# A change to a kernel

A Trainium2 kernel in raw Bass for eight cores. Each change is traced through the code before it is run; then its result is given, and at the end why.

## The inputs

From the reference program:

~~~python
D_MODEL = 1024
BATCH = 8
SEQ = 2048
DEPTH = 1
CHUNK = 64
D_PLE = 256
D_A = 512
H_A = 4
DK_A = D_A // H_A
DV_A = D_A // H_A
D_B = 512
H_B = 4
DK_B = (D_B // 2) // H_B
DV_B = D_B // H_B
GLA_RANK = 16
GLA_TAU = 16
NORM_EPS = 1e-6
IN_WIDTHS = (D_A, D_A, D_A, D_A,
             H_B * DK_B, H_B * DK_B, D_B, D_B,
             GLA_RANK,
             D_MODEL, D_MODEL)
D_IN = 4 * D_A + 2 * H_B * DK_B + 2 * D_B + GLA_RANK + 2 * D_MODEL
def setup_inputs(seed: int = 0) -> dict:
    key = jax.random.key(seed)
    ks = jax.random.split(key, 18)
    f32 = jnp.float32
    nrm = lambda k, shape, s: jax.random.normal(k, shape, f32) * s
    return {
        "x": nrm(ks[0], (BATCH, SEQ, D_MODEL), 1.0),
        "p": nrm(ks[1], (DEPTH, BATCH, SEQ, D_PLE), 1.0),
        "w_in": nrm(ks[2], (DEPTH, D_MODEL, D_IN), D_MODEL ** -0.5),
        "lb_logits": nrm(ks[3], (DEPTH + 1, D_A), 0.5),
        "w_gla_up": nrm(ks[4], (DEPTH, GLA_RANK, H_B * DK_B), GLA_RANK ** -0.5),
        "b_gla": nrm(ks[5], (DEPTH, H_B * DK_B), 0.1),
        "norm_pre": 1.0 + nrm(ks[6], (DEPTH, D_MODEL), 0.02),
        "norm_post": 1.0 + nrm(ks[7], (DEPTH, D_MODEL), 0.02),
        "head_norm_a": 1.0 + nrm(ks[8], (DEPTH, D_A), 0.02),
        "head_norm_b": 1.0 + nrm(ks[9], (DEPTH, D_B), 0.02),
        "w_branch_a": nrm(ks[10], (DEPTH, D_A, D_MODEL), D_A ** -0.5),
        "w_branch_b": nrm(ks[11], (DEPTH, D_B, D_MODEL), D_B ** -0.5),
        "w_out": nrm(ks[12], (DEPTH, D_MODEL, D_MODEL), D_MODEL ** -0.5),
        "w_ple": nrm(ks[13], (DEPTH, D_PLE, D_MODEL), D_PLE ** -0.5),
        "w_ple_gate": nrm(ks[14], (DEPTH, D_MODEL, D_MODEL), D_MODEL ** -0.5),
        "norm_ple": 1.0 + nrm(ks[15], (DEPTH, D_MODEL), 0.02),
    }
~~~

## The kernel

This version passes the check below. Parts that the changes do not touch are left out, as marked.

~~~python
import contextlib
import math
import numpy as np
import concourse.bass as bass
import concourse.mybir as mybir
from concourse.alu_op_type import AluOpType as ALU
from concourse.bass_utils import run_bass_kernel_spmd
F32 = mybir.dt.float32
BF16 = mybir.dt.bfloat16
AF = mybir.ActivationFunctionType
T = 2048
D = 1024
# ... lines 13 to 19 left out
def build_nc():
# ... lines 21 to 41 left out
    with contextlib.ExitStack() as st:
        banks = [st.enter_context(nc.psum_tensor("bank%d" % i, [128, 512], F32)) for i in range(8)]
        def sem(name):
            return st.enter_context(nc.semaphore(name))
        def bankf(i):
            return banks[i][:]
# ... lines 48 to 52 left out
        def at(name, off, shape, dt):
            n = 1
            for s in shape:
                n *= s
            v = nc.alloc_sbuf_tensor_at(name, [128, n], dt, offset=base + off).ap()
            if len(shape) == 2:
                v = v.rearrange("p (a b) -> p a b", a=shape[0])
            elif len(shape) == 3:
                v = v.rearrange("p (a b c) -> p a b c", a=shape[0], b=shape[1])
            return v
        HT, BX, BY, OA, OB, GY, W1, W2, W3, WA, CO = (
            0, 32768, 65536, 90368, 106752, 123136, 139520, 155904, 172288, 197888, 206080)
        hT = [at("hT%d" % s, HT + 8192 * s, [8, 512], BF16) for s in range(4)]
# ... lines 66 to 72 stand in the diff
        WBqk = at("WBqk", BY + 8192, [4, 8 * 128], BF16).rearrange("p a (k c) -> p a k c", k=8)
        WBq, WBk = WBqk[:, 0:2], WBqk[:, 2:4]
        WBg = at("WBg", BY + 16384, [4, 8, 128], BF16)
        Wza = at("Wza", BX, [8, 8, 128], BF16)
# ... lines 77 to 79 left out
        qs, tf, lf, cE = [[at("%s%d" % (n, i), (W1, W1 + 8192, OA, OA + 8192)[i] + 2048 * m, [512], F32)
                           for i in range(4)] for m, n in enumerate(("qs", "tf", "lf", "cE"))]
        qT = [at("qT%d" % i, W2 + 8192 * i, [4, 512], BF16) for i in range(2)]
        kT = [at("kT%d" % i, W2 + 8192 * i + 4096, [4, 512], BF16) for i in range(2)]
        vb, smk, U = [[at("%s%d" % (n, i), W3 + 2048 * m + 1024 * i, [4, 128], BF16) for i in range(2)]
# ... lines 85 to 93 left out
        aT = at("aT", W3 + 24576, [512], BF16)
# ... lines 95 to 128 left out
        ones = at("ones", CO + 2816, [128], BF16)
        wup = at("wup", CO + 3072, [256], BF16)
# ... lines 131 to 139 left out
        hna2, nbgl, lbd, lbt, c0, c1, lnc1, epsc, onec, nhalf, qbA, qbB = [
# ... lines 141 to 143 left out
        WBa = at("WBa", so, [8, 32], BF16)
# ... lines 145 to 149 left out
        d_ident, d_wup, d_mc, d_m01, d_vecs = [sem("d_" + n) for n in ("ident", "wup", "mc", "m01", "vecs")]
        d_x = [[sem("d_x%d%d" % (s, c)) for c in range(4)] for s in range(4)]
        d_wq, d_wf, d_wgt = [[sem("d_%s%d" % (n, i)) for i in range(2)] for n in ("wq", "wf", "wgt")]
        d_wv = sem("d_wv")
        d_wbqk, d_wbg, d_wbv, d_wba = [sem("d_wb" + n) for n in ("qk", "g", "v", "a")]
        d_wza, d_wzb, d_wout, d_wg = [[sem("d_%s%d" % (n, i)) for i in range(2)] for n in ("wza", "wzb", "wout", "wg")]
        d_stg = [sem("d_stg%d" % i) for i in range(2)]
        d_wple, d_gpost, d_gple = sem("d_wple"), sem("d_gpost"), sem("d_gple")
        d_pT = [sem("d_pT%d" % i) for i in range(2)]
        d_xc = [sem("d_xc%d" % i) for i in range(2)]
        d_xl = [sem("d_xl%d" % i) for i in range(4)]
        v_x1 = sem("v_x1")
        d_kt = [sem("d_kt%d" % i) for i in range(2)]
        d_x1T = [sem("d_x1T%d" % i) for i in range(2)]
# ... lines 164 to 170 stand in the diff
            sem(n) for n in ("a_q", "a_f", "a_aT", "a_ez", "a_ln", "a_E", "a_N", "a_dec", "a_g")]
        g_qz = sem("g_qz")
        v_sc, v_kT, v_cs, v_d, v_qT, v_rr, v_dl = [sem(n) for n in ("v_sc", "v_kT", "v_cs", "v_d", "v_qT", "v_rr", "v_dl")]
        p_v, p_sc, p_o, p_st, p_ss = [sem(n) for n in ("p_v", "p_sc", "p_o", "p_st", "p_ss")]
        v_v, v_smk, v_G, v_u = [sem(n) for n in ("v_v", "v_smk", "v_G", "v_u")]
        a_sq, a_rl, a_rs, g_U, g_oT, g_wab = [sem(n) for n in ("a_sq", "a_rl", "a_rs", "g_U", "g_oT", "g_wab")]
        p_za, p_zb, p_oa, p_ob, a_za, a_zb, v_ya, v_yb, g_yp = [
            sem(n) for n in ("p_za", "p_zb", "p_oa", "p_ob", "a_za", "a_zb", "v_ya", "v_yb", "g_yp")]
        p_y, a_ysq, v_ym, g_yr, v_yn, g_x1, a_x1b, p_xtr, a_x1T = [
            sem(n) for n in ("p_y", "a_ysq", "v_ym", "g_yr", "v_yn", "g_x1", "a_x1b", "p_xtr", "a_x1T")]
        p_e, a_esq, v_em, g_er, v_en, p_gt, a_gt, v_ge, v_out = [
            sem(n) for n in ("p_e", "a_esq", "v_em", "g_er", "v_en", "p_gt", "a_gt", "v_ge", "v_out")]
# ... lines 183 to 188 left out
        def _(sp):
# ... lines 190 to 220 left out
            for p in range(14):
                hh = p + 2
                s, i = divmod(hh, 2)
                j0 = first_block(hh)
# ... lines 225 to 270 left out
        def _(pool):
# ... lines 272 to 297 left out
            def o_normed(G):
                S, tt = divmod(G, 4)
                pool.wait_ge(a_rs, G + 1)
                pool.wait_ge(v_u, G + 1)
                if G >= 24:
                    pool.wait_ge(g_wab, 8)
                pool.tensor_tensor(out=oT[S][:, :, tt * 128:(tt + 1) * 128], in0=u[G % 4], in1=rstd[G % 2],
                                   op=ALU.mult).then_inc(g_oT, 1)
            def scaled_rows(k):
# ... lines 307 to 314 left out
                pool.tensor_scalar(out=o_, in0=stage[k % 2], scalar1=sc, scalar2=0.0, op0=ALU.mult,
                                   op1=ALU.add).then_inc(g_wab, 1)
            def summed(n):
# ... lines 318 to 322 left out
                elif s == 1:
                    pool.wait_ge(v_u, 32)
                else:
                    pool.wait_ge(p_y, 8 * (s - 1))
                pool.tensor_tensor(out=ypT[s % 2][:, fb, :], in0=ta[n % 2], in1=tb[n % 2], op=ALU.add).then_inc(g_yp, 1)
            pool.wait_ge(d_x[1][1], 16)
            for h in range(2):
# ... lines 330 to 335 stand in the diff
                s, i = divmod(hh, 2)
                j0 = first_block(hh)
                if p == 4:
                    pool.wait_ge(v_hT, 32)
                    pool.dma_start(out=WBa.rearrange("p a b -> p (a b)"), in_=wB_d[:, 12288:12544]).then_inc(d_wba, 16)
                    pool.dma_start(out=WBqk.rearrange("p a b c -> p (a b c)"), in_=wB_d[:, 4096:8192]).then_inc(d_wbqk, 16)
                    pool.dma_start(out=WBg.rearrange("p a b c -> p (a b c)"), in_=wB_d[:, 8192:12288]).then_inc(d_wbg, 16)
# ... lines 343 to 346 left out
                if p == 8:
                    pool.wait_ge(p_v, 16)
                    for h in range(2):
                        pool.dma_start(out=Wza[:, 4 * h:4 * h + 4].rearrange("p a b c -> p (a b c)"),
# ... lines 351 to 361 stand in the diff
            for p in (14, 15):
# ... lines 363 to 368 stand in the diff
                        pool.dma_start(out=Wout[:, 4 * h:4 * h + 4].rearrange("p a b -> p (a b)"),
                                       in_=wout_d[:, 4096 * h:4096 * (h + 1)]).then_inc(d_wout[h], 16)
                    pool.wait_ge(p_o, 28)
                    pool.dma_start(out=Wg[:, 0:4].rearrange("p a b -> p (a b)"), in_=wg_d[:, 0:4096]).then_inc(d_wg[0], 16)
                o_normed(G0 - 2)
                o_normed(G0 - 1)
                summed(n0)
                state_in(G1)
                summed(n0 + 1)
                summed(n0 + 2)
                if p == 14:
                    state_in(G1 + 1)
# ... lines 381 to 398 left out
            for t in range(12):
# ... lines 400 to 408 left out
                if early_e(t) is not None:
# ... lines 410 to 416 left out
        def _(act):
            def x_squares(s, ks):
                for k in ks:
                    if k % 2 == 0:
                        act.wait_ge(d_x[s][k // 2], 16)
# ... lines 422 to 446 stand in the diff
            def decays_A(j, e, b):
                act.wait_ge(v_d, j + 1)
                act.wait_ge(v_cs, j + 1)
                act.activation(out=cE[e], in_=lf[e], func=AF.Exp, bias=qbA[:, 0:1]).then_inc(a_E, 1)
                act.wait_ge(a_E, j + 1)
                act.activation(out=lf[e], in_=lf[e], func=AF.Exp, scale=-1.0, bias=lnc1[:, b:b + 1]).then_inc(a_N, 1)
            def low_rank(s, bank):
                act.wait_ge(p_a, s - 3)
                if s >= 5:
                    act.wait_ge(p_z, 2 * (s - 4))
                act.activation(out=aT, in_=bankf(bank), func=AF.Copy).then_inc(a_aT, 1)
            def q_k_B(j, bq, bk):
                act.wait_ge(p_q, j + 1)
                act.wait_ge(v_qT, j)
                act.activation(out=qs[0], in_=bankf(bq), func=AF.Copy).then_inc(a_q, 1)
# ... lines 462 to 475 left out
            def tile_decays(s):
                nb = 4 if s < 4 else 2
                f = 1 if s % 4 == 0 else 0
                act.wait_ge(v_dl, s + 1)
                if s >= 2:
                    act.wait_ge(v_G, 4 * (s - 1))
                    act.wait_ge(g_U, u_index(4 * (s - 1) - 1))
                act.activation(out=dec[s % 2][:, 0:nb, f:4], in_=dl[s % 2][:, 0:nb, f:4], func=AF.Exp,
                               scale=1.0 if s < 4 else -1.0 / 16).then_inc(a_dec, 1)
            def out_gate(gb, bank):
                s, h = divmod(gb, 4)
                act.wait_ge(p_g, gb + 1)
                if s >= 2:
                    act.wait_ge(v_u, 4 * (s - 1))
                act.activation(out=Gt[s % 2][:, h, :], in_=bankf(bank), func=AF.Silu).then_inc(a_g, 1)
            def o_squares(G):
                act.wait_ge(v_u, G + 1)
                if G >= 2:
                    act.wait_ge(p_ss, G - 1)
                act.activation(out=sqo[G % 2], in_=bankf(5), func=AF.Square).then_inc(a_sq, 1)
            def o_log(G):
                act.wait_ge(p_ss, G + 1)
                if G >= 2:
                    act.wait_ge(g_oT, G - 1)
                act.activation(out=rstd[G % 2], in_=bank4(7), func=AF.Ln, scale=1.0 / 128, bias=epsc[:, 0:1]).then_inc(a_rl, 1)
            def o_rstd(G):
                act.wait_ge(a_rl, G + 1)
                act.activation(out=rstd[G % 2], in_=rstd[G % 2], func=AF.Exp, scale=-0.5).then_inc(a_rs, 1)
            act.wait_ge(v_lbd, 1)
            act.activation(out=lbt, in_=lbd, func=AF.Tanh, scale=0.5).then_inc(a_lbt, 1)
            act.wait_ge(v_c, 1)
            act.activation(out=lnc1, in_=c1, func=AF.Ln).then_inc(a_lnc, 1)
            x_squares(0, range(8))
            act.wait_ge(g_const, 1)
            act.wait_ge(v_const, 1)
# ... lines 511 to 522 stand in the diff
            f_gate(1, 3, 3)
            log_A(0, 2, 0)
            log_A(1, 3, 1)
            x_squares(1, range(0, 2))
            q_gate(2, 0, 5)
            q_gate(3, 1, 6)
            x_squares(1, range(2, 4))
            f_gate(2, 0, 0)
            f_gate(3, 1, 1)
            x_log(1)
            x_rstd(1)
            log_A(2, 0, 2)
# ... lines 535 to 598 stand in the diff
            def sum_gates(n):
                act.wait_ge(p_za, n + 1)
                if n >= 2:
                    act.wait_ge(g_yp, n - 1)
                else:
                    act.wait_ge(v_kT, 24)
                    act.wait_ge(v_qT, 24)
                act.activation(out=ta[n % 2], in_=bankf(unit_bank(n, 0)), func=AF.Sigmoid).then_inc(a_za, 1)
                act.wait_ge(p_zb, n + 1)
                act.activation(out=tb[n % 2], in_=bankf(unit_bank(n, 1)), func=AF.Sigmoid).then_inc(a_zb, 1)
            for p in (14, 15):
                G0, G1 = tiles_of(p)
                n0 = 4 * (p - 14)
                for G in (G0 - 2, G0 - 1):
                    o_log(G)
# ... lines 614 to 650 left out
            def cast_x1_halves(t):
                for hf in range(2):
# ... lines 653 to 658 left out
                    ins = act.activation(out=x1b[:, hs], in_=xC(t)[:, hs], func=AF.Copy)
# ... lines 660 to 709 left out
        @block.vector
        def _(dve):
            def h_norm(s, ks=range(8)):
# ... lines 713 to 719 stand in the diff
                    dve.wait_ge(v_dl, s - 1)
                dve.tensor_copy(out=cs[s % 2][:, b, :, :],
                                in_=cE[e].rearrange("p (t m i) -> p t m i", t=4, m=2)[:, :, :, 63]).then_inc(v_cs, 1)
            def decay_logs(s):
# ... lines 724 to 738 left out
            def scan(j, e):
                dve.wait_ge(a_ln, j + 1)
                if j < 16:
                    if j >= 4:
                        dve.wait_ge(v_qT, j - 1)
                else:
                    dve.wait_ge(v_qT, j)
                dve.tensor_tensor_scan(out=cE[e], data0=mask01, data1=lf[e], initial=0.0, op0=ALU.mult,
                                       op1=ALU.add).then_inc(v_sc, 1)
            def centre(j, e):
                dve.wait_ge(v_sc, j + 1)
                c4 = cE[e].rearrange("p (t i) -> p t i", t=4)
                dve.tensor_tensor(out=lf[e].rearrange("p (t i) -> p t i", t=4), in0=c4,
                                  in1=c4[:, :, 63:64].to_broadcast([128, 4, 128]), op=ALU.subtract).then_inc(v_d, 1)
            def q_decayed(j, s, b, e):
                dve.wait_ge(a_E, j + 1)
                if s >= 2:
                    dve.wait_ge(p_o, 4 * (s - 1))
                if s < 4:
                    dve.tensor_tensor(out=qT[s % 2][:, b, :], in0=qs[e], in1=cE[e], op=ALU.mult).then_inc(v_qT, 1)
                else:
                    dve.wait_ge(g_qz, min(s - 3, 2))
                    dve.tensor_tensor(out=qT[s % 2][0:64, 2 * b, :], in0=qs[e][0:64, :], in1=cE[e][0:64, :], op=ALU.mult)
                    dve.tensor_tensor(out=qT[s % 2][64:128, 2 * b + 1, :], in0=qs[e][64:128, :],
                                      in1=cE[e][64:128, :], op=ALU.mult).then_inc(v_qT, 1)
            def k_decayed(j, s, b, e):
                dve.wait_ge(a_N, j + 1)
                if s >= 2:
                    dve.wait_ge(p_o, 4 * (s - 1))
                if s < 4:
                    dve.scalar_tensor_tensor(out=kT[s % 2][:, b, :], in0=tf[e], scalar=-1.0, in1=lf[e], op0=ALU.add,
                                             op1=ALU.mult).then_inc(v_kT, 1)
                else:
                    dve.tensor_tensor(out=kT[s % 2][:, b, :], in0=tf[e], in1=lf[e], op=ALU.mult).then_inc(v_kT, 1)
            def copy_v(G, bank):
                dve.wait_ge(p_v, G + 1)
                if G >= 2:
                    dve.wait_ge(p_st, G - 1)
                dve.tensor_copy(out=vb[G % 2].rearrange("p h c -> p (h c)"), in_=bankf(bank)).then_inc(v_v, 1)
            def mask_scores(G):
                dve.wait_ge(p_sc, G + 1)
                if G >= 2:
                    dve.wait_ge(p_o, G - 1)
                dve.tensor_tensor(out=smk[G % 2], in0=bank4(4), in1=maskc.unsqueeze(1).to_broadcast([128, 4, 128]),
                                  op=ALU.mult).then_inc(v_smk, 1)
            def state(G):
# ... lines 785 to 795 left out
                for b in range(nb):
                    ins = dve.scalar_tensor_tensor(out=Gst[:, b, :], in0=Gst[:, b, :], scalar=dec[S % 2][:, b, tt:tt + 1],
                                                   in1=pst[:, b, :], op0=ALU.mult, op1=ALU.add)
                ins.then_inc(v_G, 1)
            def gate_o(G):
                S, tt = divmod(G, 4)
                dve.wait_ge(p_o, G + 1)
                dve.wait_ge(a_g, 4 * S + 4)
                if G >= 4:
                    dve.wait_ge(g_oT, G - 3)
                dve.tensor_tensor(out=u[G % 4], in0=bank4(5), in1=Gt[S % 2][:, :, tt * 128:(tt + 1) * 128],
                                  op=ALU.mult).then_inc(v_u, 1)
# ... lines 808 to 816 left out
            def block_scan(j, s, b, e):
                scan(j, e)
                centre(j, e)
                ends(j, s, b, e)
            def block_decayed(j, s, b, e):
                q_decayed(j, s, b, e)
                k_decayed(j, s, b, e)
# ... lines 824 to 826 left out
            block_scan(0, 0, 0, 2)
            for k in range(4, 8):
                if k % 2 == 0:
                    dve.wait_ge(d_x[1][k // 2], 16)
                dve.tensor_tensor(out=hT[1][:, k, :], in0=xT[1][:, k, :], in1=xT[1][:, k, :],
                                  op=ALU.mult).then_inc(v_xsq, 1)
            block_scan(1, 0, 1, 3)
            h_norm(1)
            block_scan(2, 0, 2, 0)
            block_scan(3, 0, 3, 1)
# ... lines 837 to 887 stand in the diff
                dve.tensor_tensor(out=ta[n % 2], in0=ta[n % 2], in1=bankf(unit_bank(n, 2)), op=ALU.mult).then_inc(v_ya, 1)
                dve.wait_ge(a_zb, n + 1)
                dve.wait_ge(p_ob, n + 1)
                dve.tensor_tensor(out=tb[n % 2], in0=tb[n % 2], in1=bankf(unit_bank(n, 3)), op=ALU.mult).then_inc(v_yb, 1)
            gate_o(27)
            state(27)
            for p in (14, 15):
                G0, G1 = tiles_of(p)
                n0 = 4 * (p - 14)
                mask_scores(G0)
                copy_v(G0, 2)
                weigh(n0)
                gate_o(G0)
                state(G0)
# ... lines 902 to 989 left out
        def _(pe):
            def mm_acc(out, pairs):
                n = len(pairs)
                for i, (l, r) in enumerate(pairs):
                    ins = pe.matmul(out, lhsT=l, rhs=r, start=(i == 0), stop=(i == n - 1))
                return ins
# ... lines 996 to 1009 stand in the diff
                    pe.wait_ge(v_hT, 8 * s + k + 1)
                    for W, b, bank, done in parts:
                        ins = pe.matmul(bankf(bank), lhsT=W[:, b, k, :], rhs=hT[s][:, k, :], start=(k == 0),
                                        stop=(k == 7))
                        if k == 7:
                            ins.then_inc(done, 1)
            def project(W, b, s, bank, first=False):
                for k in range(8):
                    if first:
                        pe.wait_ge(v_hT, 8 * s + k + 1)
                    ins = pe.matmul(bankf(bank), lhsT=W[:, b, k, :], rhs=hT[s][:, k, :], start=(k == 0), stop=(k == 7))
                return ins
            def v_rows(G, bank):
                S, tt = divmod(G, 4)
                W = WAv if S < 4 else WBv
                pe.wait_ge(d_wv if S < 4 else d_wbv, 16)
                mm_acc(bankf(bank), [(hT[S % 4][:, k, tt * 128:(tt + 1) * 128], W[:, k, :])
                                     for k in range(8)]).then_inc(p_v, 1)
            def o_sums(G):
# ... lines 1029 to 1036 stand in the diff
                k_, q_, sc = kT[S % 2], qT[S % 2], bank4(4)
                t0 = tt * 128
                pe.wait_ge(v_kT, slice_blocks_done(S))
                pe.wait_ge(v_qT, slice_blocks_done(S))
# ... lines 1041 to 1044 left out
                for b in range(4 if S < 4 else 2):
                    h = slice(b, b + 1) if S < 4 else slice(2 * b, 2 * b + 2)
                    pe.matmul(sc[0:64, h, :], lhsT=k_[:, b, t0:t0 + 64], rhs=q_[:, h, t0:t0 + 128], start=True, stop=True)
                    ins = pe.matmul(sc[64:128, h, 64:128], lhsT=k_[:, b, t0 + 64:t0 + 128],
                                    rhs=q_[:, h, t0 + 64:t0 + 128], start=True, stop=True)
                ins.then_inc(p_sc, 1)
            def outputs(G):
# ... lines 1052 to 1058 left out
                for h in range(4):
                    ins = pe.matmul(o[:, h, :], lhsT=vb[G % 2][:, h, :], rhs=smk[G % 2][:, h, :], start=(h == 0),
                                    stop=(G % 16 == 0 and h == 3), skip_group_check=True)
                if G % 16:
                    pe.wait_ge(g_U, u_index(G))
                    for b in range(4 if S < 4 else 2):
                        h = slice(b, b + 1) if S < 4 else slice(2 * b, 2 * b + 2)
                        ins = pe.matmul(o[:, h, :], lhsT=U[G % 2][:, b, :], rhs=qT[S % 2][:, h, tl], start=False,
                                        stop=(b == (3 if S < 4 else 1)), skip_group_check=True)
                ins.then_inc(p_o, 1)
            def states(G):
                S, tt = divmod(G, 4)
                pe.wait_ge(d_kt[S % 2], 16 * (4 * min(S // 2 + 1, 2) + 2 * max(S // 2 - 1, 0)))
                pe.wait_ge(v_v, G + 1)
                if G >= 1:
                    pe.wait_ge(v_G, G)
                for h in range(4):
                    if G < 16:
                        ins = pe.matmul(bank4(6)[:, h, :], lhsT=kt(S)[:, tt, h, :], rhs=vb[G % 2][:, h, :], start=True,
                                        stop=True)
                    else:
                        pr = slice(64 * (h % 2), 64 * (h % 2) + 64)
                        ins = pe.matmul(bank4(6)[pr, h // 2, :], lhsT=kt(S)[:, tt, h // 2, pr], rhs=vb[G % 2][:, h, :],
                                        start=True, stop=True)
                ins.then_inc(p_st, 1)
            pe.wait_ge(g_const, 1)
            x_sums(0)
            pe.wait_ge(d_wq[0], 16)
            project_side_by_side(0, ((WAq, 0, 0, p_q), (WAq, 1, 1, p_q)))
            pe.wait_ge(d_wf[0], 16)
            project(WAf, 0, 0, 2).then_inc(p_f, 1)
            project(WAf, 1, 0, 3).then_inc(p_f, 1)
            pe.wait_ge(d_wq[1], 16)
            project(WAq, 2, 0, 5).then_inc(p_q, 1)
            project(WAq, 3, 0, 6).then_inc(p_q, 1)
            pe.wait_ge(d_wf[1], 16)
            pe.wait_ge(a_q, 1)
            project(WAf, 2, 0, 0).then_inc(p_f, 1)
# ... lines 1097 to 1193 stand in the diff
                pe.wait_ge(a_x1b, t + 1)
                if t == 12:
                    pe.wait_ge(d_ident, 16)
                if t > 12:
                    pe.wait_ge(a_x1T, t - 12)
                else:
                    pe.wait_ge(a_rl, 32)
                for k in range(8):
                    ins = pe.transpose(out=bankb(7)[:, k * 128:(k + 1) * 128], in_=x1b[:, k * 128:(k + 1) * 128],
                                       identity=ident)
                ins.then_inc(p_xtr, 1)
            def unit(n, after_v, first=True, rest=True):
                s, fb = divmod(n, 8)
                bu = [unit_bank(n, q) for q in range(4)]
                fc = slice(fb * 128, (fb + 1) * 128)
# ... lines 1209 to 1238 left out
            for p in (14, 15):
                G0, G1 = tiles_of(p)
# ... lines 1241 to 1351 left out
def make_in_maps(x, p, w_in, lb_logits, w_gla_up, b_gla, norm_pre, norm_post, head_norm_a, head_norm_b,
# ... lines 1353 to 1388 left out
    xs = np.asarray(x, dtype=np.float32)
# ... lines 1390 to 1409 left out
~~~

## The check

Each version is built for the chip and then run in the instruction-level simulator with its race detector on. The run must end, and the outputs must be finite and agree with the reference within bounds. A version can fail by a data race, a semaphore race, a deadlock, NaN or inf, wrong values, a read of memory that it has not written, or a refusal by the build. The simulator fills memory that was never written with NaN and refuses most reads of bytes that still belong to an earlier tile.

## Change 1, to the kernel above

~~~diff
--- before.py
+++ after.py
@@ -66,7 +66,7 @@
         oT = [at("oTa%d" % s, OA + 4096 * s, [4, 512], BF16) for s in range(4)] + \
              [at("oTb%d" % s, OB + 4096 * s, [4, 512], BF16) for s in range(4)]
         xT = [at("xT0", OB, [8, 512], F32), at("xT1", BY, [8, 512], F32)]
-        rstdx = at("rstdx", BY + 16384, [512], F32)
+        rstdx = [at("rstdx0", BY + 16384, [512], F32), at("rstdx1", W3 + 6144, [512], F32)]
         WAq, WAf, WAg = [at("WA" + n, BX + 8192 * i, [4, 8, 128], BF16) for i, n in enumerate("qfg")]
         WAv = at("WAv", BX + 24576, [8, 512], BF16)
         WBv = at("WBv", BY, [8, 512], BF16)
@@ -164,7 +164,7 @@
         d_out = [sem("d_out%d" % i) for i in range(2)]
         g_const, v_lbd, a_lbt, v_c, a_lnc, v_const, v_s0 = [
             sem(n) for n in ("g_const", "v_lbd", "a_lbt", "v_c", "a_lnc", "v_const", "v_s0")]
-        v_xsq = sem("v_xsq")
+        v_xsq, g_xsq = sem("v_xsq"), sem("g_xsq")
         a_xsq, p_ssq, a_xln, a_xrs, v_hT = [sem(n) for n in ("a_xsq", "p_ssq", "a_xln", "a_xrs", "v_hT")]
         p_q, p_f, p_a, p_z, p_g = [sem(n) for n in ("p_q", "p_f", "p_a", "p_z", "p_g")]
         a_q, a_f, a_aT, a_ez, a_ln, a_E, a_N, a_dec, a_g = [
@@ -330,6 +330,12 @@
                 pool.dma_start(out=WAg[:, 2 * h:2 * h + 2].rearrange("p a b c -> p (a b c)"),
                                in_=wA_d[:, 8192 + 2048 * h:8192 + 2048 * (h + 1)]).then_inc(d_wgt[h], 16)
             pool.dma_start(out=WAv.rearrange("p a b -> p (a b)"), in_=wA_d[:, 12288:16384]).then_inc(d_wv, 16)
+            def x_squares_g(s):
+                for k in range(4, 8):
+                    if k % 2 == 0:
+                        pool.wait_ge(d_x[s][k // 2], 16)
+                    pool.tensor_tensor(out=hT[s][:, k, :], in0=xT[s % 2][:, k, :], in1=xT[s % 2][:, k, :],
+                                       op=ALU.mult).then_inc(g_xsq, 1)
             for p in range(0, 14):
                 G0, G1 = tiles_of(p)
                 hh = p + 2
@@ -351,11 +357,14 @@
                                        in_=wz_d[:, 4096 * h:4096 * (h + 1)]).then_inc(d_wza[h], 16)
                         pool.dma_start(out=Wzb[:, 4 * h:4 * h + 4].rearrange("p a b c -> p (a b c)"),
                                        in_=wz_d[:, 8192 + 4096 * h:8192 + 4096 * (h + 1)]).then_inc(d_wzb[h], 16)
+                if p >= 2:
+                    pool.wait_ge(v_qT, j0)
+                    o_normed(G0 - 4)
+                    o_normed(G0 - 3)
                 state_in(G0)
+                if p < 2:
+                    x_squares_g(p + 2)
                 state_in(G1)
-                if p >= 1:
-                    o_normed(G0 - 2)
-                    o_normed(G0 - 1)
                 if 8 <= p < 12:
                     scaled_rows(2 * (p - 8))
                     scaled_rows(2 * (p - 8) + 1)
@@ -363,6 +372,8 @@
                 G0, G1 = tiles_of(p)
                 n0 = 4 * (p - 14)
                 if p == 14:
+                    o_normed(G0 - 4)
+                    o_normed(G0 - 3)
                     state_in(G0)
                     pool.wait_ge(p_g, 32)
                     for h in range(2):
@@ -422,25 +433,22 @@
                     act.activation(out=hT[s][:, k, :], in_=xT[s % 2][:, k, :], func=AF.Square).then_inc(a_xsq, 1)
             def x_log(s):
                 act.wait_ge(p_ssq, s + 1)
-                if s >= 1:
-                    act.wait_ge(v_hT, 8 * s)
-                act.activation(out=rstdx, in_=bankf(7), func=AF.Ln, scale=1.0 / D, bias=epsc[:, 0:1]).then_inc(a_xln, 1)
+                if s >= 2:
+                    act.wait_ge(v_hT, 8 * (s - 1))
+                act.activation(out=rstdx[s % 2], in_=bankf(3 if s == 3 else 7), func=AF.Ln, scale=1.0 / D, bias=epsc[:, 0:1]).then_inc(a_xln, 1)
             def x_rstd(s):
                 act.wait_ge(a_xln, s + 1)
-                act.activation(out=rstdx, in_=rstdx, func=AF.Exp, scale=-0.5).then_inc(a_xrs, 1)
-            def gates_A(j, e, bq, bf, xs=None):
+                act.activation(out=rstdx[s % 2], in_=rstdx[s % 2], func=AF.Exp, scale=-0.5).then_inc(a_xrs, 1)
+            def q_gate(j, e, bank):
                 act.wait_ge(p_q, j + 1)
                 if j >= 4:
                     act.wait_ge(v_qT, j - 1)
-                act.activation(out=qs[e], in_=bankf(bq), func=AF.Silu).then_inc(a_q, 1)
-                if xs is not None:
-                    x_squares(xs, range(4 * e, 4 * e + 2))
+                act.activation(out=qs[e], in_=bankf(bank), func=AF.Silu).then_inc(a_q, 1)
+            def f_gate(j, e, bank):
                 act.wait_ge(p_f, j + 1)
                 if j >= 4:
                     act.wait_ge(v_kT, j - 1)
-                act.activation(out=tf[e], in_=bankf(bf), func=AF.Tanh, scale=0.5).then_inc(a_f, 1)
-                if xs is not None:
-                    x_squares(xs, range(4 * e + 2, 4 * e + 4))
+                act.activation(out=tf[e], in_=bankf(bank), func=AF.Tanh, scale=0.5).then_inc(a_f, 1)
             def log_A(j, e, b):
                 act.wait_ge(a_f, j + 1)
                 act.activation(out=lf[e], in_=tf[e], func=AF.Ln, scale=c1[:, b:b + 1], bias=c0[:, b:b + 1]).then_inc(a_ln, 1)
@@ -511,12 +519,6 @@
             act.wait_ge(a_lnc, 1)
             x_log(0)
             x_rstd(0)
-            def q_gate(j, e, bank):
-                act.wait_ge(p_q, j + 1)
-                act.activation(out=qs[e], in_=bankf(bank), func=AF.Silu).then_inc(a_q, 1)
-            def f_gate(j, e, bank):
-                act.wait_ge(p_f, j + 1)
-                act.activation(out=tf[e], in_=bankf(bank), func=AF.Tanh, scale=0.5).then_inc(a_f, 1)
             q_gate(0, 2, 0)
             q_gate(1, 3, 1)
             f_gate(0, 2, 2)
@@ -535,64 +537,72 @@
             log_A(3, 1, 3)
             decays_A(0, 2, 0)
             decays_A(1, 3, 1)
-            out_gate(0, 2)
-            out_gate(1, 3)
-            out_gate(2, 5)
-            out_gate(3, 6)
             decays_A(2, 0, 2)
             decays_A(3, 1, 3)
             tile_decays(0)
-            for p in range(0, 14):
+            f_gate(4, 0, 0)
+            f_gate(5, 1, 1)
+            out_gate(0, 3)
+            out_gate(1, 5)
+            out_gate(2, 6)
+            out_gate(3, 7)
+            q_gate(4, 0, 2)
+            x_squares(2, range(0, 4))
+            o_squares(0)
+            log_A(4, 0, 0)
+            log_A(5, 1, 1)
+            x_log(2)
+            x_rstd(2)
+            decays_A(4, 0, 0)
+            decays_A(5, 1, 1)
+            q_gate(5, 1, 3)
+            out_gate(4, 0)
+            out_gate(5, 1)
+            o_squares(1)
+            for p in range(1, 14):
                 G0, G1 = tiles_of(p)
                 hh = p + 2
                 s, i = divmod(hh, 2)
                 j0 = first_block(hh)
                 bk = [(r + p) % 3 for r in range(3)]
                 if hh < 8:
-                    xs = p + 2 if p < 2 else None
-                    gates_A(j0, 0, bk[0], bk[1], xs)
-                    gates_A(j0 + 1, 1, bk[2], bk[0], xs)
-                    if p == 0:
-                        o_squares(G0)
+                    f_gate(j0, 0, 0)
+                    f_gate(j0 + 1, 1, 1)
+                    if i == 0:
+                        tile_decays(s - 1)
                     log_A(j0, 0, 2 * i)
-                    if p >= 1:
-                        o_log(G0 - 2)
                     log_A(j0 + 1, 1, 2 * i + 1)
-                    if p >= 1:
-                        o_rstd(G0 - 2)
-                    if xs == 2:
-                        x_log(2)
-                        x_rstd(2)
-                    if p >= 2:
-                        o_log(G0 - 1)
-                    decays_A(j0, 0, 2 * i)
-                    if xs == 3:
+                    o_log(G0 - 2)
+                    o_rstd(G0 - 2)
+                    if p == 2:
                         x_log(3)
                         x_rstd(3)
-                    if p >= 2:
-                        o_rstd(G0 - 1)
+                    decays_A(j0, 0, 2 * i)
+                    o_log(G0 - 1)
+                    o_rstd(G0 - 1)
                     decays_A(j0 + 1, 1, 2 * i + 1)
+                    o_squares(G0)
                     if p == 1:
-                        o_log(G0 - 1)
-                        o_rstd(G0 - 1)
+                        x_squares(3, range(0, 4))
+                    q_gate(j0, 0, 2)
+                    q_gate(j0 + 1, 1, 3)
+                    out_gate(2 * hh, 0)
+                    out_gate(2 * hh + 1, 1)
                 else:
                     if i == 0:
                         low_rank(s, bk[2])
                     q_k_B(j0, bk[0], bk[1])
+                    if p == 6:
+                        tile_decays(3)
                     log_B(j0, i, bk[2])
                     o_log(G0 - 2)
                     o_rstd(G0 - 2)
                     o_log(G0 - 1)
                     o_rstd(G0 - 1)
                     decays_B(j0)
-                if p >= 1:
                     o_squares(G0)
-                if i == 1:
-                    tile_decays(s)
-                if hh < 8:
-                    out_gate(2 * hh, bk[2])
-                    out_gate(2 * hh + 1, bk[0])
-                else:
+                    if i == 1:
+                        tile_decays(s)
                     out_gate(2 * hh, bk[0])
                     out_gate(2 * hh + 1, bk[2])
                 o_squares(G1)
@@ -713,7 +723,7 @@
                 dve.wait_ge(a_xrs, s + 1)
                 for k in ks:
                     dve.scalar_tensor_tensor(out=hT[s][:, k, :], in0=xT[s % 2][:, k, :], scalar=gpre[:, k:k + 1],
-                                             in1=rstdx, op0=ALU.mult, op1=ALU.mult).then_inc(v_hT, 1)
+                                             in1=rstdx[s % 2], op0=ALU.mult, op1=ALU.mult).then_inc(v_hT, 1)
             def ends(j, s, b, e):
                 dve.wait_ge(v_sc, j + 1)
                 if s >= 2:
@@ -837,51 +847,57 @@
             decay_logs(0)
             block_decayed(0, 0, 0, 2)
             block_decayed(1, 0, 1, 3)
-            copy_v(0, 7)
             block_decayed(2, 0, 2, 0)
             block_decayed(3, 0, 3, 1)
-            copy_v(1, 7)
-            for p in range(0, 14):
+            mask_scores(0)
+            copy_v(0, 0)
+            gate_o(0)
+            state(0)
+            mask_scores(1)
+            copy_v(1, 1)
+            block_scan(4, 1, 0, 0)
+            block_scan(5, 1, 1, 1)
+            h_norm(2, range(0, 2))
+            block_decayed(4, 1, 0, 0)
+            block_decayed(5, 1, 1, 1)
+            columns = {1: (2, (2, 5), (5, 6), None, (6, 8)), 2: (3, None, None, (0, 1), (1, 3)),
+                       3: (3, (3, 6), None, None, (6, 8))}
+            def h_columns(p, place):
+                if p in columns and columns[p][1 + place] is not None:
+                    h_norm(columns[p][0], range(*columns[p][1 + place]))
+            for p in range(1, 14):
                 G0, G1 = tiles_of(p)
                 hh = p + 2
                 s, i = divmod(hh, 2)
                 j0 = first_block(hh)
                 bk = [(r + p) % 3 for r in range(3)]
-                if p >= 1:
-                    gate_o(G0 - 1)
-                    state(G0 - 1)
-                if p in (1, 3):
-                    h_norm({1: 2, 3: 3}[p])
+                gate_o(G0 - 1)
+                state(G0 - 1)
+                h_columns(p, 0)
                 mask_scores(G0)
-                if p == 0:
-                    gate_o(G0)
-                    state(G0)
-                    mask_scores(G1)
-                else:
-                    copy_v(G0, bk[1])
-                scan(j0, 0)
-                centre(j0, 0)
-                ends(j0, s, 2 * i if hh < 8 else i, 0)
+                copy_v(G0, 0 if hh < 8 else bk[1])
+                h_columns(p, 1)
+                block_scan(j0, s, 2 * i if hh < 8 else i, 0)
                 if hh < 8:
-                    scan(j0 + 1, 1)
-                    centre(j0 + 1, 1)
-                    ends(j0 + 1, s, 2 * i + 1, 1)
-                if p >= 1:
-                    gate_o(G0)
-                    state(G0)
-                if i == 1:
+                    block_scan(j0 + 1, s, 2 * i + 1, 1)
+                gate_o(G0)
+                state(G0)
+                if hh >= 8 and i == 1:
                     decay_logs(s)
-                if p >= 1:
-                    mask_scores(G1)
-                    copy_v(G1, bk[1])
+                mask_scores(G1)
+                copy_v(G1, 1 if hh < 8 else bk[1])
+                h_columns(p, 2)
                 if hh < 8:
+                    k_decayed(j0, s, 2 * i, 0)
+                    k_decayed(j0 + 1, s, 2 * i + 1, 1)
                     q_decayed(j0, s, 2 * i, 0)
-                    k_decayed(j0, s, 2 * i, 0)
                     q_decayed(j0 + 1, s, 2 * i + 1, 1)
-                    k_decayed(j0 + 1, s, 2 * i + 1, 1)
+                    if i == 1:
+                        decay_logs(s)
                 else:
                     q_decayed(j0, s, i, 0)
                     k_decayed(j0, s, i, 0)
+                h_columns(p, 3)
             def weigh(n):
                 dve.wait_ge(a_za, n + 1)
                 dve.wait_ge(p_oa, n + 1)
@@ -996,14 +1012,14 @@
             def x_sums(s):
                 if s >= 1:
                     pe.wait_ge(a_xln, s)
-                if s == 3:
-                    pe.wait_ge(a_rl, 1)
                 for k in range(8):
                     if s == 1 and k >= 4:
                         pe.wait_ge(v_xsq, k - 3)
+                    elif k >= 4 and s >= 2:
+                        pe.wait_ge(g_xsq, 4 * (s - 2) + k - 3)
                     else:
-                        pe.wait_ge(a_xsq, (0, 8, 12, 20)[s] + k + 1)
-                    ins = pe.matmul(bankf(7), lhsT=ones, rhs=hT[s][:, k, :], start=(k == 0), stop=(k == 7))
+                        pe.wait_ge(a_xsq, (0, 8, 12, 16)[s] + k + 1)
+                    ins = pe.matmul(bankf(3 if s == 3 else 7), lhsT=ones, rhs=hT[s][:, k, :], start=(k == 0), stop=(k == 7))
                 ins.then_inc(p_ssq, 1)
             def project_side_by_side(s, parts):
                 for k in range(8):
@@ -1029,8 +1045,8 @@
                 pe.wait_ge(a_sq, G + 1)
                 if G >= 1:
                     pe.wait_ge(a_rl, G)
-                if G in (0, 1):
-                    pe.wait_ge(a_xln, 3 + G)
+                if G == 0:
+                    pe.wait_ge(a_xln, 3)
                 pe.matmul(bankf(7), lhsT=ones, rhs=sqo[G % 2], start=True, stop=True).then_inc(p_ss, 1)
             def scores(G):
                 S, tt = divmod(G, 4)
@@ -1097,97 +1113,106 @@
             pe.wait_ge(a_q, 2)
             project(WAf, 3, 0, 1).then_inc(p_f, 1)
             x_sums(1)
+            pe.wait_ge(a_f, 4)
+            project_side_by_side(1, ((WAf, 0, 0, p_f), (WAf, 1, 1, p_f), (WAq, 0, 2, p_q)))
             pe.wait_ge(d_wgt[0], 16)
-            pe.wait_ge(a_f, 1)
-            project(WAg, 0, 0, 2).then_inc(p_g, 1)
-            pe.wait_ge(a_f, 2)
-            project(WAg, 1, 0, 3).then_inc(p_g, 1)
+            project(WAg, 0, 0, 3).then_inc(p_g, 1)
+            pe.wait_ge(a_q, 3)
+            project(WAg, 1, 0, 5).then_inc(p_g, 1)
             pe.wait_ge(d_wgt[1], 16)
-            pe.wait_ge(a_q, 3)
-            project(WAg, 2, 0, 5).then_inc(p_g, 1)
             pe.wait_ge(a_q, 4)
-            project(WAg, 3, 0, 6).then_inc(p_g, 1)
-            pe.wait_ge(a_f, 4)
-            project_side_by_side(1, ((WAq, 0, 0, p_q), (WAf, 0, 1, p_f)))
+            project(WAg, 2, 0, 6).then_inc(p_g, 1)
             pe.wait_ge(a_xln, 2)
-            v_rows(0, 7)
+            project(WAg, 3, 0, 7).then_inc(p_g, 1)
+            scores(0)
+            pe.wait_ge(a_f, 5)
+            v_rows(0, 0)
             pe.wait_ge(a_g, 1)
-            project(WAq, 1, 1, 2).then_inc(p_q, 1)
+            project(WAq, 1, 1, 3).then_inc(p_q, 1)
+            pe.wait_ge(a_g, 2)
+            outputs(0)
+            pe.wait_ge(a_g, 3)
+            states(0)
+            scores(1)
+            pe.wait_ge(a_f, 6)
+            v_rows(1, 1)
+            pe.wait_ge(a_g, 4)
+            x_sums(2)
             pe.wait_ge(v_v, 1)
-            v_rows(1, 7)
+            project(WAg, 0, 1, 0).then_inc(p_g, 1)
+            outputs(1)
+            states(1)
             pe.wait_ge(v_v, 2)
-            pe.wait_ge(a_g, 2)
-            for p in range(0, 14):
+            project(WAg, 1, 1, 1).then_inc(p_g, 1)
+            for p in range(1, 14):
                 G0, G1 = tiles_of(p)
                 hh = p + 2
                 s, i = divmod(hh, 2)
                 j0 = first_block(hh)
                 bk = [(r + p) % 3 for r in range(3)]
-                if p == 0:
-                    scores(G0)
-                    pe.wait_ge(a_q, j0 + 1)
-                    project(WAf, 1, 1, bk[0]).then_inc(p_f, 1)
-                elif hh < 8:
-                    pe.wait_ge(v_v, G0)
-                    project(WAq, 2 * i, s, bk[0], i == 0).then_inc(p_q, 1)
+                if hh < 8:
                     pe.wait_ge(a_g, 2 * hh - 1)
-                    project(WAf, 2 * i, s, bk[1]).then_inc(p_f, 1)
+                    project(WAf, 2 * i, s, 0, i == 0).then_inc(p_f, 1)
                     pe.wait_ge(a_g, 2 * hh)
-                    project(WAq, 2 * i + 1, s, bk[2]).then_inc(p_q, 1)
-                    pe.wait_ge(a_q, j0 + 1)
-                    project(WAf, 2 * i + 1, s, bk[0]).then_inc(p_f, 1)
-                else:
-                    if i == 0:
-                        pe.wait_ge(d_wba, 16)
-                        pe.wait_ge(a_g, 2 * hh)
-                        for k in range(8):
-                            q = slice(32 * (k % 4), 32 * (k % 4) + 32)
-                            ins = pe.matmul(bankf(bk[2])[q, :], lhsT=WBa[:, k, :], rhs=hT[s - 4][:, k, :], start=(k < 4),
-                                            stop=(k >= 4), skip_group_check=True)
-                        ins.then_inc(p_a, 1)
-                    pe.wait_ge(d_wbqk, 16)
-                    pe.wait_ge(v_v, G0)
-                    project(WBq, i, s - 4, bk[0]).then_inc(p_q, 1)
-                    pe.wait_ge(a_g, 2 * hh)
-                    project(WBk, i, s - 4, bk[1]).then_inc(p_f, 1)
-                    pe.wait_ge(d_wup, 16)
-                    pe.wait_ge(a_aT, s - 3)
-                    pe.matmul(bankf(bk[2]), lhsT=wup[:, i * 128:(i + 1) * 128], rhs=aT, start=True,
-                              stop=True).then_inc(p_z, 1)
-                if p >= 1:
+                    project(WAf, 2 * i + 1, s, 1).then_inc(p_f, 1)
                     o_sums(G0 - 2)
-                if p >= 1:
+                    if p == 2:
+                        pe.wait_ge(a_q, j0)
+                        x_sums(3)
                     scores(G0)
                     pe.wait_ge(a_f, j0 + 1)
-                    v_rows(G0, bk[1])
-                Wg_ = WAg if hh < 8 else WBg
-                if hh < 8:
-                    pe.wait_ge(a_q, j0 + 2)
-                    g0, g1 = bk[2], bk[0]
-                else:
-                    pe.wait_ge(d_wbg, 16)
-                    pe.wait_ge(a_q, j0 + 1)
-                    g0, g1 = bk[0], bk[2]
-                project(Wg_, 2 * i, s % 4, g0).then_inc(p_g, 1)
-                if p == 1:
-                    x_sums(3)
-                elif p >= 2:
+                    v_rows(G0, 0)
+                    pe.wait_ge(a_q, j0 - 1)
+                    project(WAq, 2 * i, s, 2).then_inc(p_q, 1)
+                    outputs(G0)
+                    states(G0)
                     o_sums(G0 - 1)
+                    pe.wait_ge(a_q, j0)
+                    if p == 2:
+                        pe.wait_ge(a_xln, 4)
+                    project(WAq, 2 * i + 1, s, 3).then_inc(p_q, 1)
+                    scores(G1)
+                    pe.wait_ge(a_f, j0 + 2)
+                    v_rows(G1, 1)
+                    pe.wait_ge(v_v, G0 + 1)
+                    project(WAg, 2 * i, s, 0).then_inc(p_g, 1)
+                    outputs(G1)
+                    states(G1)
+                    pe.wait_ge(v_v, G0 + 2)
+                    project(WAg, 2 * i + 1, s, 1).then_inc(p_g, 1)
+                    continue
+                if i == 0:
+                    pe.wait_ge(d_wba, 16)
+                    pe.wait_ge(a_g, 2 * hh)
+                    for k in range(8):
+                        q = slice(32 * (k % 4), 32 * (k % 4) + 32)
+                        ins = pe.matmul(bankf(bk[2])[q, :], lhsT=WBa[:, k, :], rhs=hT[s - 4][:, k, :], start=(k < 4),
+                                        stop=(k >= 4), skip_group_check=True)
+                    ins.then_inc(p_a, 1)
+                pe.wait_ge(d_wbqk, 16)
+                pe.wait_ge(v_v, G0)
+                project(WBq, i, s - 4, bk[0]).then_inc(p_q, 1)
+                pe.wait_ge(a_g, 2 * hh)
+                project(WBk, i, s - 4, bk[1]).then_inc(p_f, 1)
+                pe.wait_ge(d_wup, 16)
+                pe.wait_ge(a_aT, s - 3)
+                pe.matmul(bankf(bk[2]), lhsT=wup[:, i * 128:(i + 1) * 128], rhs=aT, start=True,
+                          stop=True).then_inc(p_z, 1)
+                o_sums(G0 - 2)
+                scores(G0)
+                pe.wait_ge(a_f, j0 + 1)
+                v_rows(G0, bk[1])
+                pe.wait_ge(d_wbg, 16)
+                pe.wait_ge(a_q, j0 + 1)
+                project(WBg, 2 * i, s % 4, bk[0]).then_inc(p_g, 1)
+                o_sums(G0 - 1)
                 outputs(G0)
                 states(G0)
-                if p == 1:
-                    o_sums(G0 - 1)
                 scores(G1)
-                if p >= 1:
-                    pe.wait_ge(v_v, G0 + 1)
-                    v_rows(G1, bk[1])
-                else:
-                    x_sums(2)
-                if hh < 8:
-                    pe.wait_ge(a_f, j0 + 2)
-                else:
-                    pe.wait_ge(a_ez, j0 - 15)
-                project(Wg_, 2 * i + 1, s % 4, g1).then_inc(p_g, 1)
+                pe.wait_ge(v_v, G0 + 1)
+                v_rows(G1, bk[1])
+                pe.wait_ge(a_ez, j0 - 15)
+                project(WBg, 2 * i + 1, s % 4, bk[2]).then_inc(p_g, 1)
                 outputs(G1)
                 states(G1)
             def x1_cols(t):
~~~

### Trace

1. The diff, hunk by hunk.
   - Memory: `rstdx` becomes two tiles. `rstdx1` takes W3+6144 to W3+8192.
   - Semaphores: `g_xsq` is added.
   - Pool: `x_squares_g(s)` writes `hT[s]` columns 4 to 7. `o_normed` moves from G0-2, G0-1 to G0-4, G0-3, behind `v_qT >= j0`, with a catch-up at p == 14.
   - Scalar helpers: `x_log`/`x_rstd` use `rstdx[s % 2]`, and bank 3 for s == 3. `gates_A` is split into `q_gate` and `f_gate`.
   - Scalar order: trip p = 0 is unrolled. In trips with hh < 8 the order is f gates, logs, decays, `o_squares(G0)`, then q gates.
   - Vector: `h_norm` reads `rstdx[s % 2]`. Trip 0 is unrolled, `h_norm(2)` and `h_norm(3)` are cut into column ranges, and k precedes q in trips with hh < 8.
   - Tensor: `x_sums` gets new counts and bank 3. `o_sums` waits change. Trip 0 is unrolled, with f in banks 0 and 1 and q in banks 2 and 3.

2. `rstdx1`. Tiles `vb`, `smk`, `U` fill W3 to W3+6144 (three pairs of 1024 bytes), so the new tile starts just past them. What lies at W3+6144 is in left-out lines, so this stays undecided. Its first write is `x_log(1)` and its first read `h_norm(1)`, which waits `a_xrs >= 2`; writer precedes reader. The third write, `x_log(3)`, waits `v_hT >= 16`, so `h_norm(1)` has finished with it.

3. Squares counts. Scalar squares are 8 for slice 0, 4 for slice 1, 4 for slice 2 and 4 for slice 3, giving bases 0, 8, 12, 16, as in `(0, 8, 12, 16)[s]`. For s = 2, k = 4 the tensor engine waits `g_xsq >= 1`; for s = 3, k = 7 it waits `g_xsq >= 8`. Pool makes four increments at p = 0 and four at p = 1. The counts agree. Pool operands are SBUF only, so PSUM is not touched.

4. `o_normed` count. Trips 2 to 13 cover tiles 0 to 23; p = 14 adds 24, 25, then 26, 27. Nothing is skipped.
   - Does `gate_o(4)` starve? It needs `g_oT >= 1`, made by Pool at p = 2 after `v_qT >= 8`.
   - Blocks 0 to 7 are all decayed before the vector engine enters p = 2, so the wait opens.
   - `oT[0]` overlies the e = 2 tiles at OA, last used by block 1, which `v_qT >= 8` covers.

5. The unrolled tensor prelude, for a deadlock.
   - `a_f >= 4` frees banks 0 to 3 for f4, f5, q4 and gate 0. `a_q >= 3` and `a_q >= 4` free banks 5 and 6, and `a_xln >= 2` frees bank 7.
   - `v_rows(0, 0)` waits `a_f >= 5`, which is f4, read from bank 0. q5 into bank 3 waits `a_g >= 1`, which is gate 0 read from bank 3.
   - `x_sums(2)` into bank 7 waits `a_g >= 4`, the last reader of bank 7.
   - Scalar issues f4, f5 and the four gates before anything that needs `v_u`, so the prelude advances.

6. Scalar order against vector consumption of `qs`. The old `gates_A` wrote `qs[e]`, then `tf[e]`, and only later came `decays_A`. The consumer is `q_decayed`, unchanged by the diff:
   `dve.wait_ge(a_E, j + 1)`, then for s < 2 directly `dve.tensor_tensor(out=qT[s % 2][:, b, :], in0=qs[e], in1=cE[e], op=ALU.mult)`.
   It does not wait on `a_q`. Its order against the write of `qs[e]` came only from `qs` preceding the `a_E` increment on the scalar queue. Does the new order keep that?

7. Block 4: Scalar issues `q_gate(4, 0, 2)`, then squares, logs, `x_log(2)`, `x_rstd(2)`, then `decays_A(4, 0, 0)`. The increment `a_E` = 5 comes after the q4 write on a queue that the Trainium skill's PSUM page calls strict FIFO. Block 4 keeps its order.

8. Block 5: Scalar issues `decays_A(5, 1, 1)` and only then `q_gate(5, 1, 3)`.
   - `decays_A(5)` raises `a_E` to 6 with its first exponential, waits for it, runs the second exponential (`a_N` = 6), and then `q_gate(5)` waits `p_q >= 6` and writes `qs[1]`.
   - Vector runs `block_decayed(4, ...)`, then `block_decayed(5, 1, 1, 1)`, whose `q_decayed(5)` waits `a_E >= 6` and reads `qs[1]`.
   - The write of `qs[1]` for block 5 therefore comes after the increment that releases its reader. The reader can start while `lf[1]` is still being exponentiated, and it would see block 3's silu.

9. Does another vector wait order it?
   - Between `block_scan(5)` and `q_decayed(5)` come `h_norm(2, range(0, 2))`, waiting `a_xrs >= 3`, issued before `decays_A(4)`, then `q_decayed(4)` on `a_E >= 5` and `k_decayed(4)` on `a_N >= 5`. All of these are raised before `q_gate(5)`.
   - Earlier waits in this stretch, `p_sc`, `p_v`, `p_o`, `p_st`, `a_ln` and `a_g >= 4`, also come before it: `a_g` = 4 is out gate 3, issued before q4. No tensor step feeding them waits `a_q >= 6`.
   - In the other direction, `q_gate(5)` waits `v_qT >= 4`, which block 3 already satisfies, so the write does not wait for the read either. The pair is unordered both ways.

10. A middle trip, p = 1, j0 = 6: Scalar runs `decays_A(6)`, `decays_A(7)`, `o_squares(2)`, squares of slice 3, then `q_gate(6, 0, 2)` and `q_gate(7, 1, 3)`.
    - Vector runs `mask_scores(3)`, `copy_v(3, 1)`, `k_decayed(6)`, `k_decayed(7)`, then `q_decayed(6)` on `a_E >= 7`.
    - Could `copy_v(3, 1)` bring the order through `p_v >= 4`? Before `v_rows(3, 1)` the tensor engine waits `a_q >= 6` (before the second q projection) and `a_f >= 8`, never `a_q >= 7`.
    - So the read of `qs[0]` for block 6 is unordered as well, and moving k ahead of q does not change it. The same shape holds to p = 5. For hh >= 8, `q_k_B` still writes `qs[0]` before `decays_B`, so that part is as before.

11. Remaining places. `x_sums(3)` in bank 3 waits `a_q >= 8` (j0 = 8 at p = 2), which is q7's read of bank 3, and q9 into bank 3 waits `a_xln >= 4`. `h_norm` column ranges for slice 2 are 0-2, 2-5, 5-6, 6-8 and for slice 3 are 0-1, 1-3, 3-6, 6-8, all complete and in order, so `v_hT` counts stay right.

12. Weighing. Counts and bank reuse agree where lines are printed, and no cycle appears in the prelude up to block 5. Step 8 holds on every schedule: nothing orders `q_gate(5)`'s write of `qs[1]` against `q_decayed(5)`'s read, and the reader is released first. Stale values would follow, finite, but the race detector meets the unordered pair first. The undecided neighbour of `rstdx1` could only add another memory fault. The forecast is a data race on `qs[1]`.

Verdict before the run: it fails with a data race (chance of passing: 4 in 100).

### Result

The version failed with a data race.

~~~text
RaceCondition: Single-core race (core 0)
WRITE(qs1_73) without proper synchronization with prior op READ(qs1_73) which is DVE instruction #65, but this WRITE is only synchronized with DVE instructions through #60.
Prior Instruction I-2391 : DVE TensorTensor out=[dt.bfloat16@qT1_89_set+512:[[2048, 128], [1, 512]]] in=[dt.float32@qs1_73_set:[[512, 128], [1, 512]], dt.float32@cE1_85_set:[[512, 128], [1, 512]]] op=AluOpType.mult  update:S[v_qT]++1
Current Instruction I-1076 : ACT Activation out=[dt.float32@qs1_73_set:[[512, 128], [1, 512]]] in=[dt.float32@bank3_set:[[512, 128], [1, 512]], 0, 1, 0] func=ActivationFunctionType.Silu  update:S[a_q]++1
~~~

## Trying a fix

Steps 8 to 10 found it: the current WRITE is `q_gate(5, 1, 3)`, the prior READ, DVE #65, is `q_decayed(5)`, and #60 is as far as the write is ordered. A wait on `a_q` in `q_decayed` mends blocks 6 to 15 too.

~~~diff
--- before.py
+++ after.py
@@ -762,4 +762,5 @@
                                   in1=c4[:, :, 63:64].to_broadcast([128, 4, 128]), op=ALU.subtract).then_inc(v_d, 1)
             def q_decayed(j, s, b, e):
+                dve.wait_ge(a_q, j + 1)
                 dve.wait_ge(a_E, j + 1)
                 if s >= 2:
~~~

`a_q` rises once per block in block order, so `a_q >= j + 1` means that this block's `qs[e]` is written. The new risk is a cycle, but `q_gate(j)` needs only `v_qT >= j - 1`, and the printed steps before it need no later vector work. At p = 1 the projections into banks 2 and 3 also precede `v_rows(3, 1)`. A second fault in left-out lines, such as the neighbour of `rstdx1`, remains possible. Chance of passing: 82 in 100.

The patched version passed the check.

The run confirms that the patched version passes with the Scalar order kept; it was not run on a chip. The patch cures the fault: the read, and the Vector work queued behind it, now waits for the write. For blocks 0 to 4 and from 16 on the wait repeats an order already there. "`q_gate(j)` needs only `v_qT >= j - 1`" is false: it also waits `p_q >= j + 1`. Moving `q_gate` ahead of `decays_A` would undo the new order.

## Why change 1 failed

The deciding rule is in the code: a wait orders only what precedes its increment. In the passing kernel `gates_A` wrote `qs[e]` before `decays_A` raised `a_E` on the same Scalar queue, and that protected the read. The Trainium skill's overview calls engines independent apart from semaphores, so a chip could use stale or half-written values (not run).

The trace in hindsight. The forecast was right, by the true cause: step 8, with step 9 ruling out other waits.

Step 6 is false in "came only from `qs` preceding the `a_E` increment". The old Tensor stream also waited `a_q >= j0 + 1` and `a_q >= j0 + 2` ahead of matmuls whose `p_v` or `p_o` counts Vector awaited before `q_decayed`.

Step 4 is false in "the e = 2 tiles at OA, last used by block 1": block 0 uses e = 2, block 1 uses e = 3.

Step 2 is false in calling `h_norm(1)` the first read of `rstdx1`: `x_rstd(1)` reads it in place before that, after its wait for `a_xln >= 2`, so the writer still precedes the reader. Step 2 left the bytes at W3+6144 open, on left-out lines; the patched version keeps `rstdx1` there and passes, which settles it for the simulator only. Step 4's tile numbers rest on the left-out `tiles_of`.

To carry over. When a producer is moved later on its engine's queue, check each consumer for a wait, direct or through another engine, on a count raised by the producer itself or by something ordered after it; a wait on a count raised by an instruction that used to follow it, and now precedes it, no longer orders the pair by itself.
